# A change to a kernel

A Trainium2 kernel in Tile. Each change is traced through the code before it is run; then its result is given, and at the end why.

## The inputs

From the reference program:

~~~python
D_MODEL = 2048
BATCH = 1
SEQ = 256
DEPTH = 1
D_MIX = D_MODEL
LRU_WIDTH = D_MIX // 2
CONF_WIDTH = D_MIX - LRU_WIDTH
LRU_HEADS = 8
LRU_HEAD_DIM = LRU_WIDTH // LRU_HEADS
LRU_CONV_WIDTH = 4
LRU_C = 8.0
CONF_GROUPS = 8
CONF_KERNEL = 31
IN_COLS = 2 * LRU_WIDTH + 2 * CONF_WIDTH
PEER_HEADS = 8
PEER_N_KEYS = 128
PEER_N_EXPERTS = PEER_N_KEYS * PEER_N_KEYS
PEER_TOPK = 16
PEER_QUERY_DIM = 256
PEER_HALF = PEER_QUERY_DIM // 2
PEER_BLOCK = 128
N_MOD = 6
EPS = 1e-6
kernel_name = "hymba_rglru_conformer_peer_block"
_drawn_inputs = setup_inputs
def setup_inputs(seed: int = 0) -> dict:
    key = jax.random.key(seed)
    ks = jax.random.split(key, 26)
    f32 = jnp.float32
    nrm = lambda k, shape, s: jax.random.normal(k, shape, f32) * s
    gain = lambda k, n: 1.0 + 0.02 * jax.random.normal(k, (DEPTH, n), f32)
    u_a = jax.random.uniform(ks[14], (DEPTH, LRU_WIDTH), f32, 0.9, 0.999)
    s_l = u_a ** (1.0 / LRU_C)
    lru_lambda = jnp.log(s_l) - jnp.log1p(-s_l)
    return {
        "x": jax.random.normal(ks[0], (BATCH, SEQ, D_MODEL), f32),
        "c": jax.random.normal(ks[1], (BATCH, D_MODEL), f32),
        "w_mod": nrm(ks[2], (DEPTH, D_MODEL, N_MOD * D_MODEL), 0.2 * D_MODEL ** -0.5),
        "b_mod": nrm(ks[3], (DEPTH, N_MOD * D_MODEL), 0.02),
        "g_pre_mix": gain(ks[4], D_MODEL),
        "g_post_mix": gain(ks[5], D_MODEL),
        "g_pre_ffn": gain(ks[6], D_MODEL),
        "g_post_ffn": gain(ks[7], D_MODEL),
        "w_in": nrm(ks[8], (DEPTH, D_MODEL, IN_COLS), D_MODEL ** -0.5),
        "lru_conv_w": nrm(ks[9], (DEPTH, LRU_CONV_WIDTH, LRU_WIDTH), LRU_CONV_WIDTH ** -0.5),
        "lru_conv_b": nrm(ks[10], (DEPTH, LRU_WIDTH), 0.02),
        "lru_wa": nrm(ks[11], (DEPTH, LRU_HEADS, LRU_HEAD_DIM, LRU_HEAD_DIM), LRU_HEAD_DIM ** -0.5),
        "lru_ba": nrm(ks[12], (DEPTH, LRU_WIDTH), 0.02),
        "lru_wx": nrm(ks[13], (DEPTH, LRU_HEADS, LRU_HEAD_DIM, LRU_HEAD_DIM), LRU_HEAD_DIM ** -0.5),
        "lru_bx": nrm(ks[15], (DEPTH, LRU_WIDTH), 0.02),
        "lru_lambda": lru_lambda,
        "conf_dw_w": nrm(ks[16], (DEPTH, CONF_KERNEL, CONF_WIDTH), CONF_KERNEL ** -0.5),
        "conf_dw_b": nrm(ks[17], (DEPTH, CONF_WIDTH), 0.02),
        "conf_ln_g": gain(ks[18], CONF_WIDTH),
        "conf_ln_b": nrm(ks[19], (DEPTH, CONF_WIDTH), 0.02),
        "w_out": nrm(ks[20], (DEPTH, D_MIX, D_MODEL), D_MIX ** -0.5),
        "peer_wq": nrm(ks[21], (DEPTH, D_MODEL, PEER_HEADS * PEER_QUERY_DIM), D_MODEL ** -0.5),
        "peer_subkeys": nrm(ks[22], (DEPTH, PEER_HEADS, 2, PEER_N_KEYS, PEER_HALF), PEER_HALF ** -0.5),
        "peer_u": nrm(ks[23], (DEPTH, PEER_N_EXPERTS, D_MODEL), D_MODEL ** -0.5),
        "peer_v": nrm(ks[24], (DEPTH, PEER_N_EXPERTS, D_MODEL), PEER_HEADS ** -0.5),
    }
def setup_inputs(seed=0):
    import zlib
    import numpy as np
    out = dict(_drawn_inputs(seed))
    spreads = {}
    factors = {'g_pre_mix': 7.232,
     'g_post_mix': 6.913,
     'g_pre_ffn': 2.962,
     'g_post_ffn': 36.622,
     'lru_conv_b': 4.052,
     'lru_ba': 8.0,
     'lru_bx': 8.0,
     'conf_dw_b': 16.348,
     'conf_ln_g': 27.63,
     'conf_ln_b': 24.458}
    for name, (base, spread) in spreads.items():
        noise = np.random.default_rng([zlib.crc32(name.encode()), seed]).standard_normal(out[name].shape)
        drawn = base * np.exp(spread * noise) if base else spread * noise
        out[name] = __import__('jax').numpy.asarray(drawn.astype(out[name].dtype))
    for name, factor in factors.items():
        out[name] = (out[name] * factor).astype(out[name].dtype)
    return out
~~~

## The kernel

This version passes the check below. Parts that the changes do not touch are left out, as marked.

~~~python
import itertools
import numpy as np
from contextlib import ExitStack
import concourse.bass as bass
import concourse.bacc as bacc
import concourse.tile as tile
from concourse import mybir
from concourse.bass_utils import run_bass_kernel_spmd
F32 = mybir.dt.float32
F32R = mybir.dt.float32r
I32 = mybir.dt.int32
U32 = mybir.dt.uint32
BF = mybir.dt.bfloat16
AF = mybir.ActivationFunctionType
OP = mybir.AluOpType
PSUM = bass.MemoryType.PSUM
DRAM = bass.MemoryType.DRAM
T = 256
D = 2048
KT = D // 128
W = 1024
CT = W // 128
CK = 31
LK = 4
NH = 8
NK = 128
TOPK = 16
NE = NK * NK
EPS = 1e-6
HP = 120
HPV = 40
NU = 16
DMAF = 1.0
LAG = 3
DOTS = 3
SLACK = 0
UG = 2
EG = 2
COLR = 48
BURST = 1
AHEAD = 10
RB = 8
QPARTS = ((0, 6), (6, 12), (12, 16))
MANV = {mybir.EngineType.DVE}
RKB = 28
CHUNK = 4
WLAG = 5
KB = ((0, 3), (3, 6), (6, 9), (9, 12), (12, 14), (14, 16))
PRH = 1000
BST = (0,)
MIT = (1, 1, 0)
NPP = 1
NMISC = 2
GM = ("11010110", "11010110", "00111100", "10110010")
HPW = 0
VLAG = 3
KSPL = 6
TLAG = 3
XUF = 4
ORDER = 1
WO = (1, 0)
MSTEP = (1, 0)
NFIRST = 10
NACC = 5
DU = 1536
KU = DU // 128
GU = D - DU
KSL = (6, 6, 4)
DV = 1536
GV = D - DV
UPARTS = ((0, 6), (6, 12))
PCOLS = {}
# ... lines 73 to 79 left out
NPC = _n
def build(nc, tc, A, stop=None):
    ctx = ExitStack()
    pool = lambda name, bufs=1, **kw: tc.tile_pool(name=name, bufs=bufs, **kw)
    keep = ctx.enter_context(pool("keep"))
    dram = ctx.enter_context(pool("dram", space=DRAM))
    def split(h, l, src, eng=None):
        nc.scalar.activation(h, src, AF.Copy)
        (eng or nc.vector).tensor_tensor(l, src, h, op=OP.subtract)
    ident = keep.tile([128, 128], F32, name="ident")
    iot = keep.tile([128, 128], F32, name="iot")
    identr = keep.tile([128, 128], F32R, name="identr")
    ipart = keep.tile([128, 1], F32, name="ipart")
    npart = keep.tile([128, 1], F32, name="npart")
    epsc = keep.tile([128, 1], F32, name="epsc")
    sel = keep.tile([128, 1], F32, name="sel")
    g2col = keep.tile([128, KT], F32, name="g2col")
    modc = keep.tile([128, 6, KT], F32, name="modc")
    bmc = keep.tile([128, 6 * KT], F32, name="bmc")
    gpf = keep.tile([128, KT], F32, name="gpf")
    cs32 = keep.tile([128, KT, 32], F32, name="cs32")
    ei = keep.tile([128, 2, NK], I32, name="ei")
    gt = keep.tile([128, 2, NK], F32, name="gt")
    tab = keep.tile([128, 1], F32, name="tab")
    actg = keep.tile([128, 2, NK], F32, name="actg")
# ... lines 105 to 113 left out
    x1t = dram.tile([128, KT, T], F32, name="x1t")
    x1d = dram.tile([2, 128, D], F32, name="x1d")
    cold = dram.tile([2, 128, NK], BF, name="cold")
    g2d = dram.tile([KT, 128], F32, name="g2d")
    R = ctx.enter_context(pool("rf")).tile([128, RKB * 256], F32, name="R")
    slots = ctx.enter_context(pool("rh"))
    def slot(tag, kb, dt=F32):
        return slots.tile([128, kb * 256], dt, tag=tag, name=f"s{tag}")
    def view(v, shape, dt):
        if dt != F32 and dt != F32R:
            v = v.bitcast(dt)
        if len(shape) == 2:
            v = v.rearrange("p (a b) -> p a b", b=shape[1])
        elif len(shape) == 3:
            v = v.rearrange("p (a b c) -> p a b c", b=shape[1], c=shape[2])
        return v
    class Area:
        def __init__(self, a, b, of=None):
            self.at, self.end, self.of = int(a * 256), int(b * 256), R if of is None else of
        def t(self, *shape, dt=F32):
            n = int(np.prod(shape)) * mybir.dt.size(dt) // 4
            v = self.of[:, self.at:self.at + n]
            self.at += n
            assert self.at <= self.end, (self.at / 256, self.end / 256)
            return view(v, shape, dt)
        def ring(self, n, *shape, dt=F32):
            return Ring([self.t(*shape, dt=dt) for _ in range(n)])
    class Ring:
        def __init__(self, aps):
            self.aps = aps
            self.n = 0
        def __call__(self):
            self.n += 1
            return self.aps[(self.n - 1) % len(self.aps)]
    kc = lambda v: v.rearrange("p (k c) -> p k c", c=128)
    hp = [[slot(f"{x}{i}", n, F32R).rearrange("p (k t) -> p k t", t=T) for i, n in enumerate(KSL)] for x in "hl"]
    hcol = lambda x, k: hp[x][min(k // KSL[0], 2)][:, k - KSL[0] * min(k // KSL[0], 2), :]
    hH = lambda k: hcol(0, k)
    hL = lambda k: hcol(1, k)
    p1 = ExitStack()
    p1p = p1.enter_context(pool("p1"))
    PF = Area(0, 76, p1p.tile([128, 76 * 256], F32, name="PF"))
    PR = Area(0, 52, p1p.tile([128, 52 * 256], F32R, name="PR"))
    sb = Area(0, 12, slot("b", 12, F32R))
    wring = PF.ring(3, 4, 512)
    fring = PF.ring(4, KT // 2, 128)
    Hring = Ring([PR.t(8, 128) for i in range(3)] + [sb.t(8, 128)])
    Lring = Ring([PR.t(8, 128) for i in range(2)] + [sb.t(8, 128) for i in range(2)])
    yH, yL = PR.t(KT, T), PR.t(KT, T)
    xT = PF.t(KT, T)
    xn = yT = PF.t(KT, T)
    zc = yT[:, CT:, :]
    spare = [[v[:, a:a + 4, :].rearrange("p a b -> p (a b)").rearrange("p (k c) -> p k c", c=128) for a in at]
             for v, at in ((yH, (8, 12)), (yL, (8, 12)))]
    zrow = PF.t(512, dt=BF)[:1]
    nc.gpsimd.memset(zrow, 0.0)
    ar = Area(0, RKB)
    prm = ar.t(NPC)
    onesD = ar.t(128)
    onesW = ar.t(128)
    csil, a1, g1, a2 = (ar.t(KT) for _ in range(4))
    sp4 = ar.t(CT)
    spt = [ar.t(CT) for _ in range(5)]
    tr_ = lambda n, *sh: ar.ring(n, *sh)
    modsR = tr_(1, 512)
    sqR, rsR = tr_(2, T), tr_(2, T)
    wdw = ar.t(CK * CT)
    hba = ar.t(2, CT)
    mx = ar.t(T)
    xlR, sgR, lwR, rR, giR = (tr_(2, T) for _ in range(5))
    omR, rcR, avR = (Ring([PF.t(T)]), Ring([PF.t(T)]), Ring([PF.t(T)]))
    xpR = tr_(2, T + LK - 1)
    zR = tr_(3, T + CK - 1)
    zs = ar.t(T)
    psA = ExitStack()
    pp = psA.enter_context(pool("pp", NPP, space=PSUM))
    pacc = psA.enter_context(pool("pacc", NACC, space=PSUM))
    pmisc = psA.enter_context(pool("pmisc", NMISC, space=PSUM))
    with tc.high_priority(offset=PRH):
        nc.sync.dma_start(prm, A["prm"])
    def col(name, i=None):
        a, b = PCOLS[name]
        return prm[:, a:b] if i is None else prm[:, a + i:a + i + 1]
    nc.vector.memset(onesD, 1.0 / D)
    nc.vector.memset(onesW, 1.0 / W)
# ... lines 199 to 206 left out
    misc = lambda: pmisc.tile([128, 512], F32, name="misc")
    accum = lambda: pacc.tile([128, T], F32, name="acc")
    pick = lambda v: v.rearrange("p (j q) -> p j q", q=4)
    def modchunk(m, j):
        ps = pp.tile([128, 512], F32, name="modps")
        for a in range(4):
            t = wring()
            with tc.high_priority(offset=HP):
                nc.sync.dma_start(t, wm[a * 512:a * 512 + 512, m * D + j * 512:m * D + j * 512 + 512]
                                 .rearrange("(g p) n -> p g n", p=128))
            for g in range(4):
                nc.tensor.matmul(ps[32 * g:32 * g + 32, :], cs32[:, 4 * a + g, :], t[:, g, :], start=a == 0, stop=a == 3,
                                 tile_position=(0, 32 * g))
            if a < 3:
                yield
        s = modsR()
        nc.scalar.activation(s, ps, AF.Copy)
        tp = misc()
        for q in range(4):
            nc.tensor.matmul(tp[:, q:q + 1], s[:, 128 * q:128 * q + 128], sel, start=True, stop=True)
        nc.vector.tensor_tensor(modc[:, m, 4 * j:4 * j + 4], tp[:, :4], bmc[:, m * KT + 4 * j:m * KT + 4 * j + 4],
                                op=OP.add)
        yield
    def modfull(m, new, misc, ring, st, n, dma, k0=0, k1=KT):
        ps = new()
        for a in range(0, D, n):
            for k in range(k0, k1):
                t = ring()
                with tc.high_priority(offset=HP):
                    dma.dma_start(t.rearrange("p (g c) -> p g c", g=4),
                                  wm[k * 128:(k + 1) * 128, m * D:m * D + D]
                                  .rearrange("p (g c) -> p g c", g=4)[:, :, a // 4:(a + n) // 4])
                for g in range(4):
                    nc.tensor.matmul(ps[32 * g:32 * g + 32, a // 4:(a + n) // 4], cs32[:, k, :],
                                     t[:, g * n // 4:(g + 1) * n // 4], start=k == k0, stop=k == k1 - 1,
                                     tile_position=(0, 32 * g))
                if k < k1 - 1 or a + n < D:
                    yield
        s = st()
        nc.scalar.activation(s, ps, AF.Copy)
        tp = misc()
        for q in range(4):
            nc.tensor.transpose(tp[:, 128 * q:128 * q + 128], s[:, 128 * q:128 * q + 128], ident)
        nc.vector.tensor_tensor(pick(modc[:, m, :]), tp.rearrange("p (q j r) -> p j q r", q=4, r=32)[:, :, :, 0],
                                pick(bmc[:, m * KT:m * KT + KT] if k0 == 0 else modc[:, m, :]), op=OP.add)
        yield
    def inv_rms(ms):
        r = rsR()
        nc.scalar.activation(r, ms, AF.Sqrt, bias=epsc)
        nc.vector.reciprocal(r, r)
        return r
    def meansq(src, ones, n):
        ps = misc()
        for k in range(n):
            sq = sqR()
            nc.scalar.activation(sq, src(k), AF.Square)
            nc.tensor.matmul(ps[:, :T], ones, sq, start=k == 0, stop=k == n - 1)
        return ps[:, :T]
    for q in range(4):
        with tc.high_priority(offset=PRH):
            nc.sync.dma_start(xT[:, 4 * q:4 * q + 4, :], A["xT"][:, 4 * q:4 * q + 4, :])
    ms = meansq(lambda k: xT[:, k, :], onesD, KT)
    nc.scalar.activation(mx, ms, AF.Copy)
    rstd = inv_rms(ms)
    for q in range(4):
# ... lines 272 to 291 left out
    def hchunk(j):
        sl = slice(4 * j, 4 * j + 4)
        nc.vector.scalar_tensor_tensor(a1[:, sl], modc[:, 1, sl], 1.0, col("g_pre_mix")[:, sl], op0=OP.add, op1=OP.mult)
        for k in range(4 * j, 4 * j + 4):
            nc.vector.tensor_scalar(xn[:, k, :], xn[:, k, :], a1[:, k:k + 1], modc[:, 0, k:k + 1], op0=OP.mult, op1=OP.add)
            split(hH(k), hL(k), xn[:, k, :])
    KH = KT // 2
    def slab(ps, src, k0, k1, rh, rl, first, last):
        n = k1 - k0
        w, h, l = (x()[:, :n, :] for x in (fring, Hring, Lring))
        with tc.high_priority(offset=HP):
            nc.sync.dma_start(w, src[:, k0:k1, :])
            split(h, l, w)
        for k in range(k0, k1):
            nc.tensor.matmul(ps, h[:, k - k0, :], rh(k), start=first and k == k0, stop=False)
            nc.tensor.matmul(ps, h[:, k - k0, :], rl(k), start=False, stop=False)
        for k in range(k0, k1):
            nc.tensor.matmul(ps, l[:, k - k0, :], rh(k), start=False, stop=last and k == k1 - 1)
    def slab32(ps, src, k0, k1, rhs, first, last):
        w = fring()[:, :k1 - k0, :]
        with tc.high_priority(offset=HP):
            nc.sync.dma_start(w, src[:, k0:k1, :])
        for k in range(k0, k1):
            nc.tensor.matmul(ps, w[:, k - k0, :], rhs(k), start=first and k == k0, stop=last and k == k1 - 1)
    mring = lambda: wring().rearrange("p a b -> p (a b)")
    mods = itertools.chain(*(modfull(m, lambda: pp.tile([128, 512], F32, name="modps"), misc, mring, modsR, D, nc.sync)
                             for m in (2, 4, 3)))
    def modstep(n=1):
        for _ in range(n):
            next(mods, None)
    begun = {}
    def begin(j, i):
        ct = (3, 2, 0, 1)[i % 4] * CT + i // 4
        if j == 0:
            if i % 2 == 0:
                begun[ct] = pacc.tile([128, 512], F32, name="acc")
                nc.tensor.matmul(begun[ct], zrow[:, :128], zrow, start=True, stop=False)
            else:
                begun[ct] = begun[ct - CT if i % 4 == 3 else ct + CT]
        slab(begun[ct][:, i % 2 * T:i % 2 * T + T], A["w_in"][ct], 4 * j, 4 * j + 4, hH, hL, False, j == 3 and i % 2 == 1)
# ... lines 332 to 342 left out
        r.aps = r.aps + more
# ... lines 344 to 347 left out
    def proj(ct):
        if ct in begun:
            i = ct // CT % 2
            return begun.pop(ct)[:, (1 - i if ct >= 2 * CT else i) * T:][:, :T]
        ps = accum()
        for a in range(2):
            if a:
                slab(ps, A["w_in"][ct], KH, KT, hH, hL, False, True)
            else:
                slab32(ps, A["w_in"][ct], 0, KH, lambda k: xn[:, k, :], True, False)
            modstep(next(mcount))
        return ps
# ... lines 360 to 393 left out
        ps = misc()
# ... lines 395 to 415 left out
    def confln():
        ps = misc()
        nc.tensor.matmul(ps[:, :T], onesW, zs, start=True, stop=True)
        mu = rsR()
        nc.scalar.activation(mu, ps[:, :T], AF.Copy)
        for c in range(CT):
            nc.vector.tensor_tensor(zc[:, c, :], zc[:, c, :], mu, op=OP.subtract)
        rs = inv_rms(meansq(lambda k: zc[:, k, :], onesW, CT))
        for c in range(CT):
            nc.vector.tensor_tensor(zc[:, c, :], zc[:, c, :], rs, op=OP.mult)
            nc.scalar.activation(zc[:, c, :], zc[:, c, :], AF.Silu, bias=col("conf_ln_b", c), scale=col("conf_ln_g", c))
            split(yH[:, CT + c, :], yL[:, CT + c, :], zc[:, c, :])
# ... lines 428 to 440 left out
        r.aps = [v for v in r.aps if not any(v is w for w in more)]
# ... lines 442 to 444 left out
    sums = [xlR(), xlR(), omR()]
    prR = Ring([rcR(), avR()])
    last = []
    GO = 4
# ... lines 449 to 468 left out
    for i, ps in enumerate((pst[0][:, :T], pst[1][:, :T], pst[1][:, T:])):
        nc.tensor.matmul(ps, onesD, sums[i], start=True, stop=False)
        nc.tensor.matmul(ps, onesD, last[i], start=False, stop=True)
    mod2 = modfull(5, lambda: pp.tile([128, 512], F32, name="modps"), misc,
                   lambda: wring().rearrange("p a b -> p (a b)"), modsR, D, nc.sync, 0, KSPL)
    bc = lambda v, n: v[:, None, :].to_broadcast([128, n, T])
    def addy(a, b):
        s = (slice(None), slice(a, b))
        nc.vector.tensor_tensor(yT[s], yT[s], bc(ry, b - a), op=OP.mult)
        nc.vector.tensor_tensor(xT[s], yT[s], xT[s], op=OP.add)
    def norm(a, b):
        s = (slice(None), slice(a, b))
        i = min(a // KSL[0], 2)
        p = (slice(None), slice(a - i * KSL[0], b - i * KSL[0]))
        nc.vector.tensor_tensor(yT[s], xT[s], bc(rx, b - a), op=OP.mult)
        for k in range(a, b):
            nc.scalar.activation(yT[:, k, :], yT[:, k, :], AF.Identity, scale=a2[:, k:k + 1], bias=modc[:, 3, k:k + 1])
        nc.scalar.activation(hp[0][i][p], yT[s], AF.Copy)
    def low(a, b):
        s = (slice(None), slice(a, b))
        i = min(a // KSL[0], 2)
        p = (slice(None), slice(a - i * KSL[0], b - i * KSL[0]))
        nc.vector.tensor_tensor(hp[1][i][p], yT[s], hp[0][i][p], op=OP.subtract)
# ... lines 492 to 529 left out
    HB = (GU + 511) // 512
    ph2 = psB.enter_context(pool("ph2", space=PSUM))
    pacc = psB.enter_context(pool("paccB", 5 - HB, space=PSUM))
    pmisc = psB.enter_context(pool("pmiscB", 1, space=PSUM))
    h2n = ph2.tile([128, 2, 512 * HB], F32, name="h2n")
# ... lines 535 to 538 left out
    S = ctx.enter_context(pool("sp")).tile([128, NK // RB, T, RB], F32, name="S")
    Sf = S.rearrange("p b t r -> p (b t r)")
    def srow(r):
        return S[:, r // RB, :, r % RB]
    def flat(a, n):
        return Sf[:, a * T:(a + n) * T]
    def rows(a, n):
        return flat(a, n).rearrange("p (a b) -> p a b", b=T)
    UW = UPARTS[0][1]
    ua = Area(0, RKB - 9)
    sb = Area(0, 12, slot("b", 12, F32R))
    uHr = sb.ring(2, UW, 128)
    uLr = sb.ring(2, UW, 128)
# ... lines 552 to 556 left out
    jkR = ua.ring(2, 60)
    csR, piR, pfR, exR, nmR = (ua.ring(2, TOPK, dt=d) for d in (F32, U32, F32, F32, F32))
    tk1 = ua.at / 256
    ufR = Area(RKB - 9, RKB).ring(3, UW * 128)
    guS = [ua.t(GU) for _ in range(int((ua.end - ua.at) // GU))]
    sub = kc(flat(0, 8))
    qring = Ring([rows(8, 2), rows(10, 2)])
    nc.sync.dma_start(sub, A["sub"])
    units = []
    ef = actg
    dve = lambda n, ap=0, w=1.0: 69 + n * w / 0.96 + 61 * ap
    def topk(h, tt, s0):
        v, ix = vR(), ixR()
        for step in range(5):
            for a in range(2):
# ... lines 572 to 577 left out
                elif step == 3:
                    nc.vector.max(v[:, a, 8:16], s0[:, a, :])
                else:
                    nc.vector.max_index(ix[:, a, 8:16], v[:, a, 8:16], s0[:, a, :])
                yield dve(NK)
        xf = xfR()
        nc.scalar.activation(xf[:, 0, :], ix[:, 0, :], AF.Copy, scale=float(NK))
        nc.scalar.activation(xf[:, 1, :], ix[:, 1, :], AF.Copy)
        cd, ce = cdR(), ceR()
        for o, src in ((cd, v), (ce, xf)):
            nc.scalar.activation(o[:, 0:16], src[:, 1, :], AF.Identity, bias=src[:, 0, 0:1])
            nc.vector.tensor_tensor(o[:, 16:40].rearrange("p (i j) -> p i j", j=8),
                                    src[:, 0, 1:4, None].to_broadcast([128, 3, 8]),
                                    src[:, 1:2, 0:8].to_broadcast([128, 3, 8]), op=OP.add)
            nc.vector.tensor_tensor(o[:, 40:52].rearrange("p (i j) -> p i j", j=3),
                                    src[:, 0, 4:8, None].to_broadcast([128, 4, 3]),
                                    src[:, 1:2, 0:3].to_broadcast([128, 4, 3]), op=OP.add)
            nc.scalar.activation(o[:, 52:60], src[:, 0, 8:16], AF.Identity, bias=src[:, 1, 0:1])
            yield 2 * dve(24)
        cs, pi, pf = csR(), piR(), pfR()
        nc.vector.max(cs[:, 0:8], cd)
        yield dve(60)
        nc.vector.max_index(pi[:, 0:8], cs[:, 0:8], cd)
        yield dve(60)
        nc.vector.match_replace(cd, cs[:, 0:8], cd, -3.0e38)
        yield dve(60)
        nc.vector.max(cs[:, 8:16], cd)
        yield dve(60)
        nc.vector.max_index(pi[:, 8:16], cs[:, 8:16], cd)
        yield dve(60)
        nc.scalar.activation(pf, pi, AF.Copy)
        nm, ex = nmR(), exR()
        o = h * TOPK
        nc.scalar.activation(nm[:, 0:1], cs[:, 0:1], AF.Copy, scale=-1.0)
        nc.scalar.activation(ex, cs, AF.Exp, bias=nm[:, 0:1], accum_out=nm[:, 1:2])
        yield 0
        for k in range(TOPK):
            nc.vector.scalar_tensor_tensor(jkR(), iot[:, :60], pf[:, k:k + 1], ce, op0=OP.is_equal, op1=OP.mult,
                                           accum_out=ef[:, tt, o + k:o + k + 1])
            if k % 2:
                yield 2 * dve(60, 1)
        nc.vector.reciprocal(nm[:, 2:3], nm[:, 1:2])
        nc.scalar.activation(gt[:, tt, o:o + TOPK], ex, AF.Copy, scale=nm[:, 2:3])
        units.extend((tt, o + k) for k in range(TOPK))
        yield dve(8)
    asked = [False]
    tops, free, dots, gone, lent, late = [], list(guS), [], [], {}, []
    clock = [0, 0.0, 0.0]
    def whole(tt, s_):
        nc.vector.tensor_copy(ei[:, tt, s_:s_ + EG], ef[:, tt, s_:s_ + EG])
        clock[1] -= dve(EG)
    def gathers():
        while free and units and clock[2] > 0:
            clock[2] -= GU * 512 / 360
            g = free.pop(0)
            tt, s_ = units.pop(0)
            if s_ % EG == 0 and not asked[0]:
                whole(tt, s_)
            nc.gpsimd.indirect_dma_start(out=g, out_offset=None, in_=A["ug"],
                                         in_offset=bass.IndirectOffsetOnAxis(ap=ei[:, tt, s_:s_ + 1], axis=0))
            dots.append((g, tt, s_, clock[0]))
    def dot():
        g, tt, s_, _ = dots.pop(0)
        nc.vector.scalar_tensor_tensor(gjR(), g, 1.0, h2n[:, tt, :GU], op0=OP.mult, op1=OP.mult,
                                       accum_out=actg[:, tt, s_:s_ + 1])
        if not any(g is x for x in gone):
            free.append(g)
        return dve(GU)
    def retire(r):
        for at in [x for x in lent if r <= x - x % RB < r + AHEAD]:
            g = lent.pop(at)
            gone.append(g)
            free[:] = [f for f in free if f is not g]
            late.append((at - at % RB, g))
        for x in [x for x in late if x[0] <= r]:
            late.remove(x)
            while any(d[0] is x[1] for d in dots):
                dot()
    def lend(at):
        lent[at] = flat(at, UG)[:, :GU]
        free.append(lent[at])
    def fill(ns, load, pe):
        clock[0] += 1
        clock[1] += ns
        clock[2] = min(clock[2] + (pe - load) * DMAF, BURST * GU * 512 / 360)
        gathers()
        while clock[1] > 0:
            if tops and tops[0][0] + TLAG <= clock[0] and (clock[0] % DOTS or not (dots and dots[0][3] + LAG <= clock[0])):
                t = tops.pop(0)
                try:
                    clock[1] -= next(t[1])
                    tops.insert(min(1, len(tops)), t)
                except StopIteration:
                    gathers()
            elif dots and dots[0][3] + LAG <= clock[0]:
                clock[1] -= dot()
                gathers()
            else:
                clock[1] = 0.0
    def finish():
        for t in tops.pop(0)[1]:
            clock[1] -= t
        gathers()
    def piece(ps, src, k0, k1, end, late=False):
        n = (k1 - k0) * 128
        w = kc(ufR()[:, :n])
        uh, ul = uHr(), uLr()
        with tc.high_priority(offset=HP):
            nc.sync.dma_start(w, src[:, k0:k1, :])
            split(uh[:, :k1 - k0], ul[:, :k1 - k0], w)
        for k in range(k0, k1):
            nc.tensor.matmul(ps, uh[:, k - k0, :], hH(k), start=k == 0, stop=False)
            if not late:
                nc.tensor.matmul(ps, uh[:, k - k0, :], hL(k), start=False, stop=False)
        for k in range(k0, k1):
            nc.tensor.matmul(ps, ul[:, k - k0, :], hH(k), start=False, stop=k == end - 1)
        for k in range(k0, k1 if late else k0):
            nc.tensor.matmul(ps, uh[:, k - k0, :], hL(k), start=False, stop=False)
    def room(k0, k1):
        n = (k1 - k0) * 128
        fill((k1 - k0) * 327 - dve(n) + SLACK, n * 512 / 360, (k1 - k0) * 327)
    urows = list(range(NK // 2, NK)) + list(range(NK // 2))
    state = {}
    def upiece():
        if "parts" not in state or not state["parts"]:
            state["r"] = r = urows.pop(0)
            state["parts"] = list(UPARTS)
            state["ps"] = accum()
            retire(r)
            if r == 60 - 3 * XUF - 4:
                ufR.aps = [v for v in ufR.aps if not any(v is w for w in more)] + last
        r, ps = state["r"], state["ps"]
        k0, k1 = state["parts"].pop(0)
        piece(ps, A["ud"][r], k0, k1, KU)
        if k1 == KU:
            nc.scalar.activation(srow(r), ps, AF.Copy)
        room(k0, k1)
    for at in list(range(12, 60 - 3 * XUF - UG, UG)) + list(range(102, 129 - UG, UG)):
        lend(at)
    more = [flat(60 - 3 * i - 3, 3) for i in range(XUF)]
    with tc.manual_schedule(engines={mybir.EngineType.DVE}):
        for h in range(NH):
            if h != 1:
                n = 4 if h == 0 else 2
                cols = [accum() for _ in range(n)]
                for k0, k1 in QPARTS:
                    for a in range(n):
                        piece(cols[a], A["wq"][2 * h + a], k0, k1, KT, h == 0 and k0 == 0)
                        room(k0, k1)
                qss = [qring() for _ in range(n // 2)]
                for a in range(n):
                    nc.scalar.activation(qss[a // 2][:, a % 2, :], cols[a], AF.Copy)
            qs = qss.pop(0)
            if h == 0:
                nc.scalar.activation(tab, qs[:, 0, :1], AF.Exp, scale=0.0)
            if h == 0:
                ufR.aps = ufR.aps + more
            for tt in range(2):
                ps = misc()
                for a in range(2):
                    nc.tensor.matmul(ps[:, 128 * a:128 * a + 128], qs[:, a, tt * 128:tt * 128 + 128],
                                     sub[:, 2 * h + a, :], start=True, stop=True)
                while len(tops) >= 2:
                    finish()
                sc = scR()
                nc.scalar.activation(sc, ps[:, :256].rearrange("p (a b) -> p a b", a=2), AF.Copy)
                tops.append((clock[0], topk(h, tt, sc)))
            for _ in range(NU):
                upiece()
        while tops:
            upiece()
    e2 = ei.rearrange("p a b -> p (a b)")
    ci, c16 = flat(60, 1).bitcast(I32), flat(61, 1).bitcast(BF)[:, :2 * NK]
    def columns():
        for tt, s_ in units:
            if s_ % EG == 0:
                whole(tt, s_)
        nc.vector.tensor_scalar(ci, e2, NK - 1, None, op0=OP.bitwise_and)
        nc.vector.tensor_copy(c16, ci)
        for tt in range(2):
            nc.sync.dma_start(cold[tt], c16[:, tt * 128:tt * 128 + 128])
    xa = Area(tk0, tk1)
    last = xa.ring(int(xa.end - xa.at) // (UW * 128), UW * 128).aps
    with tc.manual_schedule(engines={mybir.EngineType.DVE}):
        while urows or state["parts"]:
            if not asked[0] and (not units or urows[:1] == [COLR]):
                columns()
                asked[0] = True
            upiece()
        while dots or units:
            clock[2] = 1e9
            gathers()
            dot()
    ta = Area(10, 16)
    trs = [ta.t(4, 128) for _ in range(2)]
    ra = Area(16, 19)
    ri, rf, cf = ra.t(2 * NK, dt=I32), ra.t(2 * NK), ra.t(2 * NK)
    nc.vector.tensor_scalar(ri, e2, 7, None, op0=OP.logical_shift_right)
    nc.vector.tensor_copy(rf, ri)
    nc.vector.tensor_scalar(ri, e2, NK - 1, None, op0=OP.bitwise_and)
    nc.vector.tensor_copy(cf, ri)
    for tt in range(2):
        sl = slice(tt * 128, tt * 128 + 128)
        for a, b, srcs in ((0, 3, (rf[:, sl], cf[:, sl], gt[:, tt, :])), (3, 4, (actg[:, tt, :],))):
            ps = misc()
            for i, src in enumerate(srcs):
                nc.tensor.transpose(ps[:, 128 * i:128 * i + 128], src, ident)
            nc.scalar.activation(trs[tt][:, a:b, :], ps[:, :128 * (b - a)].rearrange("p (a b) -> p a b", b=128), AF.Copy)
    nc.scalar.activation(tab, gt[:, 1, NK - 1:], AF.Gelu_apprx_tanh)
    psB.close()
    psM = ExitStack()
    pm = psM.enter_context(pool("pm", space=PSUM))
    pp = psM.enter_context(pool("ppM", space=PSUM))
    pG = psM.enter_context(pool("pG", 3, space=PSUM))
    pW = psM.enter_context(pool("pW", 3, space=PSUM))
    va = Area(0, 10)
    wn = va.t(2, NK)
    og = va.t(2, GV)
    jk2 = va.t(128, dt=BF)
    ss = [va.t(4) for _ in range(2)]
    AtR = Area(0, 4, slot("l2", 4)).ring(8, 128)
    xa = Area(10, RKB)
    vfR = Ring([xa.t(DV) for _ in range(3)][::-1])
    BtR = Area(0, 6, slot("h0", 6)).ring(3, 4, 128)
    ba = Area(0, 6, slot("h1", 6))
    wts = [[ba.t(128) for _ in range(3)] for tt in range(2)]
    TG = 4
    rawR = Ring(ta.ring(2, TG, NK, dt=BF).aps + ba.ring(3, TG, NK, dt=BF).aps)
    cbR = Ring(Area(0, 4, slot("h2", 4, F32R)).ring(2, TG, NK).aps + Area(0, 12, slot("b", 12, F32R)).ring(6, TG, NK).aps)
    la = [Area(0, 6, slot(x, 6)) for x in ("l0", "l1")]
    mr = Ring([x.t(1024) for x in la])
    xiR = Ring([x.t(4, 128) for x in la])
    xoR = Ring([og[:, i, :] for i in range(2)])
    def turn():
        for tt in range(2):
            for q in range(0, KT, 4):
                xi, xo = xiR(), xoR()
                nc.sync.dma_start(xi, x1t[:, q:q + 4, tt * 128:tt * 128 + 128])
                ps = pm.tile([128, 512], F32, name="pm")
                for i in range(4):
                    nc.tensor.transpose(ps[:, 128 * i:128 * i + 128], xi[:, i, :], ident)
                nc.scalar.activation(xo, ps, AF.Copy)
                nc.sync.dma_start(x1d[tt, :, 128 * q:128 * q + 512], xo)
                yield
    turns = turn()
    mst = va.t(512)
    mods = modfull(5, lambda: pp.tile([128, 512], F32, name="modps"), lambda: pm.tile([128, 512], F32, name="pm"), mr,
                   lambda: mst, 1024, nc.sync, KSPL)
    NG = 2 * NK // TG
    cbs, Gs = {}, {}
    at = lambda g: (g * TG // NK, g * TG % NK)
    def onehot(g):
        tt, c0 = at(g)
        raw, cb = rawR(), cbR()
        cbs[g] = cb
        nc.sync.dma_start(raw, cold[tt, c0:c0 + TG, :].rearrange("t s -> (t s)")[None, :]
                          .to_broadcast([128, TG * NK]).rearrange("p (t s) -> p t s", t=TG))
        nc.scalar.activation(cb, raw, AF.Abs, bias=npart)
        nc.scalar.activation(cb, cb.bitcast(F32), AF.Relu, scale=-1.0, bias=1.0)
    def scores(g):
        cb = cbs.pop(g)
        G = pG.tile([128, TG, 128], F32, name="G")
        Gs[g] = G
        for i in range(TG):
            nc.tensor.matmul(G[:, i, :].rearrange("p (b r) -> p b r", r=RB), cb[:, i, :].bitcast(F32),
                             S[:, :, TG * g + i, :], start=True, stop=True)
    def choose(g, i):
        tt, c0 = at(g)
        tl = c0 + i
        nc.vector.scalar_tensor_tensor(jk2, iot, trs[tt][:, 0, tl:tl + 1], Gs[g][:, i, :], op0=OP.is_equal, op1=OP.mult,
                                       accum_out=wts[tt][0][:, tl:tl + 1])
    def gated(g, last):
        tt, c1 = at(g)
        tr, (aT, ge, wT) = trs[tt], wts[tt]
        sl = slice(c1 + TG - CHUNK * TG, c1 + TG)
        if last:
            nc.vector.tensor_tensor(wT[:, sl], ge[:, sl], tr[:, 2, sl], op=OP.mult)
        else:
            nc.vector.tensor_tensor(aT[:, sl], aT[:, sl], tr[:, 3, sl], op=OP.add)
            nc.scalar.activation(ge[:, sl], aT[:, sl], AF.Gelu_apprx_tanh)
    Wps = {}
    def sides(g):
        tt, b = at(g)
        Bt = BtR()
        Wps[g] = Bt, pW.tile([128, TG, 128], F32, name="W")
        for i in range(TG):
            eng = nc.vector if g >= NG - WLAG + 1 and i % 2 else nc.gpsimd
            eng.tensor_scalar(Bt[:, i, :], iot, trs[tt][:, 1, b + i:b + i + 1], None, op0=OP.is_equal)
    def weigh(g, i):
        tt, b = at(g)
        At, (Bt, Wp) = AtR(), Wps[g]
        nc.vector.tensor_scalar(At, iot, trs[tt][:, 0, b + i:b + i + 1], wts[tt][2][:, b + i:b + i + 1], op0=OP.is_equal,
                                op1=OP.mult)
        nc.tensor.matmul(Wp[:, i, :], Bt[:, i, :], At, start=True, stop=True)
    def put(g):
        Wp = Wps.pop(g)[1]
        nc.scalar.activation(S[:, :, TG * g:TG * g + TG, :], Wp.rearrange("p t (b r) -> p b t r", r=RB), AF.Copy)
    for g in range(3):
        onehot(g)
    with tc.manual_schedule(engines={mybir.EngineType.DVE, mybir.EngineType.PE}):
        scores(0)
        for n in range(NG + WLAG):
# ... lines 880 to 883 left out
            if n >= WLAG:
                sides(n - WLAG)
            for i in range(TG):
                if n < NG:
                    choose(n, i)
                if n >= WLAG:
                    weigh(n - WLAG, i)
            if n >= WLAG:
                put(n - WLAG)
            if n % CHUNK == CHUNK - 1 and n < NG:
                gated(n, False)
            if n % CHUNK == 0 and 0 < n <= NG:
                gated(n - 1, True)
            if n >= 5 and n % 5 < 2:
                next(mods, None)
            if n % 7 == 6:
                next(turns, None)
        for tt in range(2):
            ps = pm.tile([128, 512], F32, name="pm")
            nc.tensor.transpose(ps[:, :128], wts[tt][2], ident)
            nc.vector.tensor_copy(wn[:, tt, :], ps[:, :128])
    for _ in mods:
        pass
    nc.vector.tensor_tensor(g2col, modc[:, 5, :], gpf, op=OP.mult)
    ps = pm.tile([128, 512], F32, name="pm")
    nc.tensor.transpose(ps[:KT, :128], g2col, ident)
    nc.scalar.activation(mst[:KT, :128], ps[:KT, :128], AF.Copy)
    nc.sync.dma_start(g2d, mst[:KT, :128])
    psM.close()
    vctx = ExitStack()
    pm = vctx.enter_context(pool("pmV", space=PSUM))
    out = [[vctx.enter_context(pool(f"po{i}{n}", space=PSUM)).tile([128, 512], F32, name=f"o{i}{n}")
            for n in range(DV // 512)] for i in range(2)]
    units = [(tt, s_) for tt in range(2) for s_ in range(NK)]
    sb = Area(0, 12, slot("b", 12, F32R))
    vHr = Ring([slot("l0", 6, F32R), sb.t(DV), slot("h0", 6, F32R)])
    vLr = Ring([slot("l1", 6, F32R), slot("h1", 6, F32R)])
    WR = sb.ring(3, 2, T)
    def wsplit(r, a=0, b=T):
        ww = WR() if a == 0 else wlast.pop(0)
        if b < T:
            wlast.append(ww)
        with tc.high_priority(offset=HPV):
            split(ww[:, 0, a:b], ww[:, 1, a:b], srow(r)[:, a:b])
        return ww[:, 0, :], ww[:, 1, :]
    wlast = []
    gvs, asked = [v for x in ("h2", "l2") for v in Area(0, 4, slot(x, 4)).ring(2, GV).aps], []
    def vgather():
        tt, s_ = units.pop(0)
        g = gvs.pop(0)
        nc.gpsimd.indirect_dma_start(out=g, out_offset=None, in_=A["vg"],
                                     in_offset=bass.IndirectOffsetOnAxis(ap=ei[:, tt, s_:s_ + 1], axis=0))
        asked.append((g, tt, s_))
    def vadd():
        g, tt, s_ = asked.pop(0)
        if s_ == 0:
            nc.vector.tensor_scalar(og[:, tt, :], g, wn[:, tt, s_:s_ + 1], None, op0=OP.mult)
        else:
            nc.vector.scalar_tensor_tensor(og[:, tt, :], g, wn[:, tt, s_:s_ + 1], og[:, tt, :], op0=OP.mult, op1=OP.add)
        gvs.append(g)
    g2r = flat(16, 8)
    x1 = [flat(24 + 8 * tt, 8) for tt in range(2)]
    def vload(r, eng=None):
        v, vh, vl = vfR(), vHr(), vLr()
        with tc.high_priority(offset=HPV):
            nc.sync.dma_start(v, A["vd"][r])
            split(vh, vl, v, eng)
        return vh, vl
    def vmul(r, w, v, tts=(0, 1), ns=range(DV // 512)):
        (wh, wl), (vh, vl) = w, v
        for a, b in ((wh, vh), (wl, vh), (wh, vl)):
            for tt in tts:
                for n in ns:
                    nc.tensor.matmul(out[tt][n], a[:, tt * 128:tt * 128 + 128],
                                     b[:, 512 * n:512 * n + 512], start=r == 0 and a is wh and b is vh,
                                     stop=r == NK - 1 and b is vl)
    vs = [vload(r) for r in range(2)]
    with tc.high_priority(offset=HPW):
        ws = [wsplit(r, 0, 128) for r in range(2)]
        for r in range(2):
            vmul(r, ws[r], vs[r], (0,))
    with tc.manual_schedule(engines=MANV):
        for r in range(2):
            wsplit(r, 128)
        wnext = wsplit(2)
        for r in range(NK):
            if r < 2:
                vmul(r, ws[r], vs[r], (1,))
            else:
                v, w = vload(r), wnext
                if r < NK - 1:
                    wnext = wsplit(r + 1)
                if r < NK - 2:
                    vmul(r, w, v)
                else:
                    vs[r - NK], ws[r - NK] = v, w
                if r == NK - 1:
                    for tt in range(2):
                        for n in range(DV // 512):
                            for i in range(2):
                                vmul(r - 1 + i, ws[i], vs[i], (tt,), (n,))
            if r == 48:
                nc.sync.dma_start(g2r, g2d.rearrange("k c -> (k c)")[None, :].to_broadcast([128, D]))
                for tt in range(2):
                    nc.sync.dma_start(x1[tt], x1d[tt])
            if r == 8:
                nc.scalar.activation(tab, w[0][:, :1].bitcast(F32), AF.Sqrt, scale=0.0, bias=epsc)
            if r % RB == RB - 1 and r < 16:
                gvs.extend(flat(r - RB + 1 + i, 2)[:, :GV] for i in range(0, RB, 2))
            for _ in range(0 if r < VLAG else 3 if r < 3 * VLAG else 2):
                if asked:
                    vadd()
            while gvs and units and r < NK - 1:
                vgather()
    assert not units and not asked
    with tc.manual_schedule(engines=MANV):
        for tt in range(2):
            y = flat(48 + 8 * tt, 8)
            s = ss[tt]
            nc.scalar.activation(y[:, DV:], og[:, tt, :], AF.Square, accum_out=s[:, 3:4])
            for n in range(3):
                c = slice(512 * n, 512 * n + 512)
# ... lines 1006 to 1010 left out
            for n in (3, 0, 1, 2):
                c = slice(512 * n, 512 * n + 512)
                src = out[tt][n] if c.stop <= DV else og[:, tt, :]
                add = nc.vector.tensor_tensor if tt and n < 3 else nc.gpsimd.tensor_tensor
                if tt and n == 3:
                    nc.scalar.activation(y[:, c], src, AF.Copy, scale=s[:, 3:4])
                    nc.gpsimd.tensor_tensor(y[:, c], y[:, c], g2r[:, c], op=OP.mult)
                else:
                    nc.vector.scalar_tensor_tensor(y[:, c], src, s[:, 3:4], g2r[:, c], op0=OP.mult, op1=OP.mult)
                add(y[:, c], y[:, c], x1[tt][:, c], op=OP.add)
                nc.sync.dma_start(A["out"][tt * 128:tt * 128 + 128, c], y[:, c])
    vctx.close()
    ctx.close()
def arrays(i):
    c_ = np.ascontiguousarray
    def cols(v):
        return v.reshape(-1, 128).T
    def slabs(w):
        n = w.shape[1] // 128
        return c_(w.reshape(w.shape[0] // 128, 128, n, 128).transpose(2, 1, 0, 3))
    prm = np.concatenate([cols(i[n][0]) if i[n][0].ndim == 1 else cols(i[n][0].reshape(-1)) for n in PCOLS], axis=1)
    return {
        "prm": c_(prm),
# ... lines 1034 to 1039 left out
        "sub": c_(i["peer_subkeys"][0].reshape(2 * NH, NK, 128).transpose(2, 0, 1)),
        "ud": c_(i["peer_u"][0][:, :DU].reshape(NK, NK, KU, 128).transpose(0, 3, 2, 1)),
        "ug": c_(i["peer_u"][0][:, DU:]),
        "vd": c_(i["peer_v"][0][:, :DV].reshape(NK, NK, DV)),
        "vg": c_(i["peer_v"][0][:, DV:]),
    }
def kernel(**inputs):
    arrs = arrays({k: np.asarray(v) for k, v in inputs.items()})
    nc = bacc.Bacc("TRN2", target_bir_lowering=False, num_devices=1)
    A = {k: nc.dram_tensor(f"in_{k}_dram", v.shape, F32, kind="ExternalInput").ap() for k, v in arrs.items()}
    A["out"] = nc.dram_tensor("out_0_dram", (T, D), F32, kind="ExternalOutput").ap()
    with tile.TileContext(nc) as tc:
        build(nc, tc, A)
    res = run_bass_kernel_spmd(nc, [{f"in_{k}_dram": v for k, v in arrs.items()}], core_ids=[0])
    return np.asarray(res.results[0]["out_0_dram"]).reshape(1, T, D)
~~~

## The check

Each version is built for the chip and then run in the instruction-level simulator with its race detector on. The run must end, and the outputs must be finite and agree with the reference within bounds. A version can fail by a data race, a semaphore race, a deadlock, NaN or inf, wrong values, a read of memory that it has not written, or a refusal by the build. The simulator fills memory that was never written with NaN and refuses most reads of bytes that still belong to an earlier tile. Tile gives a tile its slot at its first write; tiles of one tag take their slots in the order in which the code first writes them, while other ready work may be reordered; a deadlock over slots is found when the kernel is built. The race detector takes semaphore waits and drains, with what follows from them, as order. Queue order serves between TensorE's matmuls and transposes, except in the row-tile case below; on another engine it does not order a compute instruction's write after an earlier compute instruction's read, whatever the distance. It also counts as data races, when nothing orders them, two engines on one PSUM bank and 32-partition quadrant, reads included; two matmuls from different row tiles of one tiling mode into one bank and quadrant; and two Pool instructions in which different Q7 cores both read or both write the same 16 partitions, the cores being counted from each operand's start partition. A wait on an engine's compute instruction covers its earlier compute instructions. Most reads of SBUF or PSUM bytes last written under another tensor's name are refused, padding included.

## Change 1, to the kernel above

~~~diff
--- before.py
+++ after.py
@@ -146,10 +146,12 @@
             self.n += 1
             return self.aps[(self.n - 1) % len(self.aps)]
     kc = lambda v: v.rearrange("p (k c) -> p k c", c=128)
-    hp = [[slot(f"{x}{i}", n, F32R).rearrange("p (k t) -> p k t", t=T) for i, n in enumerate(KSL)] for x in "hl"]
+    hb = [slot(f"c{i}", 2 * n, F32R).rearrange("p (k a t) -> p k a t", a=2, t=T) for i, n in enumerate(KSL)]
+    hp = [[v[:, :, a, :] for v in hb] for a in range(2)]
     hcol = lambda x, k: hp[x][min(k // KSL[0], 2)][:, k - KSL[0] * min(k // KSL[0], 2), :]
     hH = lambda k: hcol(0, k)
     hL = lambda k: hcol(1, k)
+    hHL = lambda k: hb[min(k // KSL[0], 2)][:, k - KSL[0] * min(k // KSL[0], 2)].rearrange("p a t -> p (a t)")
     p1 = ExitStack()
     p1p = p1.enter_context(pool("p1"))
     PF = Area(0, 76, p1p.tile([128, 76 * 256], F32, name="PF"))
@@ -678,6 +680,17 @@
         for t in tops.pop(0)[1]:
             clock[1] -= t
         gathers()
+    def pair(ps, src, k0, k1, end):
+        n = (k1 - k0) * 128
+        w = kc(ufR()[:, :n])
+        uh, ul = uHr(), uLr()
+        with tc.high_priority(offset=HP):
+            nc.sync.dma_start(w, src[:, k0:k1, :])
+            split(uh[:, :k1 - k0], ul[:, :k1 - k0], w)
+        for k in range(k0, k1):
+            nc.tensor.matmul(ps, uh[:, k - k0, :], hHL(k), start=k == 0, stop=False)
+        for k in range(k0, k1):
+            nc.tensor.matmul(ps[:, :T], ul[:, k - k0, :], hH(k), start=False, stop=k == end - 1)
     def piece(ps, src, k0, k1, end, late=False):
         n = (k1 - k0) * 128
         w = kc(ufR()[:, :n])
@@ -698,20 +711,34 @@
         fill((k1 - k0) * 327 - dve(n) + SLACK, n * 512 / 360, (k1 - k0) * 327)
     urows = list(range(NK // 2, NK)) + list(range(NK // 2))
     state = {}
+    sums = []
+    accum2 = lambda: pacc.tile([128, 2 * T], F32, name="acc")
+    def halves():
+        r, ps = sums.pop(0)
+        nc.scalar.activation(srow(r), ps[:, :T], AF.Copy)
+        nc.vector.tensor_tensor(srow(r), ps[:, T:], srow(r), op=OP.add)
+        clock[1] -= dve(T)
     def upiece():
         if "parts" not in state or not state["parts"]:
             state["r"] = r = urows.pop(0)
             state["parts"] = list(UPARTS)
-            state["ps"] = accum()
+            state["ps"] = accum() if r >= NK // 2 else accum2()
             retire(r)
             if r == 60 - 3 * XUF - 4:
                 ufR.aps = [v for v in ufR.aps if not any(v is w for w in more)] + last
         r, ps = state["r"], state["ps"]
         k0, k1 = state["parts"].pop(0)
-        piece(ps, A["ud"][r], k0, k1, KU)
-        if k1 == KU:
-            nc.scalar.activation(srow(r), ps, AF.Copy)
+        if r >= NK // 2:
+            piece(ps, A["ud"][r], k0, k1, KU)
+            if k1 == KU:
+                nc.scalar.activation(srow(r), ps, AF.Copy)
+        else:
+            pair(ps, A["ud"][r], k0, k1, KU)
+            if k1 == KU:
+                sums.append((r, ps))
         room(k0, k1)
+        if len(sums) > 1 or sums and not urows and not state["parts"]:
+            halves()
     for at in list(range(12, 60 - 3 * XUF - UG, UG)) + list(range(102, 129 - UG, UG)):
         lend(at)
     more = [flat(60 - 3 * i - 3, 3) for i in range(XUF)]
@@ -795,16 +822,17 @@
     og = va.t(2, GV)
     jk2 = va.t(128, dt=BF)
     ss = [va.t(4) for _ in range(2)]
-    AtR = Area(0, 4, slot("l2", 4)).ring(8, 128)
+    c0, c1, c2 = (slot(f"c{i}", 2 * n) for i, n in enumerate(KSL))
+    AtR = Area(0, 4, c2).ring(8, 128)
     xa = Area(10, RKB)
     vfR = Ring([xa.t(DV) for _ in range(3)][::-1])
-    BtR = Area(0, 6, slot("h0", 6)).ring(3, 4, 128)
-    ba = Area(0, 6, slot("h1", 6))
+    BtR = Area(0, 6, c0).ring(3, 4, 128)
+    ba = Area(6, 12, c0)
     wts = [[ba.t(128) for _ in range(3)] for tt in range(2)]
     TG = 4
     rawR = Ring(ta.ring(2, TG, NK, dt=BF).aps + ba.ring(3, TG, NK, dt=BF).aps)
-    cbR = Ring(Area(0, 4, slot("h2", 4, F32R)).ring(2, TG, NK).aps + Area(0, 12, slot("b", 12, F32R)).ring(6, TG, NK).aps)
-    la = [Area(0, 6, slot(x, 6)) for x in ("l0", "l1")]
+    cbR = Ring(Area(4, 8, c2).ring(2, TG, NK).aps + Area(0, 12, slot("b", 12, F32R)).ring(6, TG, NK).aps)
+    la = [Area(a, a + 6, c1) for a in (0, 6)]
     mr = Ring([x.t(1024) for x in la])
     xiR = Ring([x.t(4, 128) for x in la])
     xoR = Ring([og[:, i, :] for i in range(2)])
@@ -916,8 +944,9 @@
             for n in range(DV // 512)] for i in range(2)]
     units = [(tt, s_) for tt in range(2) for s_ in range(NK)]
     sb = Area(0, 12, slot("b", 12, F32R))
-    vHr = Ring([slot("l0", 6, F32R), sb.t(DV), slot("h0", 6, F32R)])
-    vLr = Ring([slot("l1", 6, F32R), slot("h1", 6, F32R)])
+    c1, c0 = (Area(0, 12, slot(x, 12, F32R)) for x in ("c1", "c0"))
+    vHr = Ring([c1.t(DV), sb.t(DV), c0.t(DV)])
+    vLr = Ring([c1.t(DV), c0.t(DV)])
     WR = sb.ring(3, 2, T)
     def wsplit(r, a=0, b=T):
         ww = WR() if a == 0 else wlast.pop(0)
@@ -927,7 +956,7 @@
             split(ww[:, 0, a:b], ww[:, 1, a:b], srow(r)[:, a:b])
         return ww[:, 0, :], ww[:, 1, :]
     wlast = []
-    gvs, asked = [v for x in ("h2", "l2") for v in Area(0, 4, slot(x, 4)).ring(2, GV).aps], []
+    gvs, asked = Area(0, 8, slot("c2", 8)).ring(4, GV).aps, []
     def vgather():
         tt, s_ = units.pop(0)
         g = gvs.pop(0)
~~~

### Trace

1. The diff, in order.
 - `hb`: tags c0, c1, c2 of 12, 12 and 8 KiB replace h0–h2 and l0–l2. `hp` becomes strided views and `hHL` is a 512-wide view.
 - `pair`: a 512-column matmul into `ps`, then a low-part matmul into `ps[:, :T]`.
 - `sums` is rebound; `accum2` and `halves` are new. `halves` does an ACT copy, then a DVE add into `srow(r)`.
 - `upiece`: rows below 64 use `pair` and defer the evacuation through `sums`.
 - The middle phase takes AtR, BtR, wts, raw, cb, mr and xi from c0, c1 and c2.
 - The last phase takes vHr, vLr and gvs from the same tags.

2. Slot sizes. `slot` takes kb*256 floats. For c0, 2*6 KiB is 3072 floats, which is 6*2*256, so the rearrange fits; c2 is 2048 = 4*2*256. The old tags summed to 32 KiB and so do the new ones. Growth is zero.

3. Does `hHL` form one legal moving operand? `hb[i][:, k']` is [128, 2, 256] with steps 256 and 1, so it merges to 512 contiguous F32R elements. The page on TensorE in the Trainium skill allows 128×512 moving, and 512 fp32 outputs fill one 2 KiB bank. For k = 11, min(11//6, 2) = 1 and k' = 5, inside c1. `hH` and `hL` are the a = 0 and a = 1 halves, written by `norm` and `low` under the same tile. It is legal.

4. Do the accumulation flags keep the sum? For row 0, k = 0 issues `start=True` over all 512 columns, which clears and sets the whole bank. Later `uh` matmuls add to both halves: the left holds uh·hH and the right uh·hL. The `ul` matmuls add to the left. Nothing restarts the bank, and the second piece begins at k0 = 6 with start False. The right half never gets `stop=True`; the page on PSUM says that flag has no effect on the chip, and `begin` likewise leaves a half without its own stop in code that passes. The sum is complete.

5. PSUM slots. The pool `paccB` has 5 − HB = 4 buffers, with HB = 1 since GU = 512. [128, 256] and [128, 512] tiles named "acc" each take one bank. Deferral keeps `ps` of row r until the end of row r+1, so about two tiles are live beside none from the query projection, since rows below 64 start after 8 heads × 16 pieces = 128 pieces = 64 rows. Four slots suffice without a cycle.

6. Do ACT and DVE collide on that bank in `halves`? ACT reads `ps[:, :T]` and writes `srow(r)`; the DVE reads `ps[:, T:]` and that same `srow(r)`. The read of `srow(r)` makes the DVE wait for ACT, so the two accesses of the bank are ordered. The DVE has one PSUM tensor input and one in SBUF, which is legal.

7. Does the later write of `srow(r)` break lending? `retire(r)` flushes dots on blocks starting at or below r before row r begins, and the ring `more` (flats 42 to 60) is dropped at r = 38. A later write only moves further after those reads. The use of `flat(60, 1)` and `flat(61, 1)` by `columns` comes at COLR = 48, before rows 56 to 63 are written. Order holds.

8. Is every row evacuated? The trigger is `if len(sums) > 1 or sums and not urows and not state["parts"]: halves()`, a single call.
 - Row 0, second piece: sums = [0], length 1, `urows` non-empty, so no call.
 - Row 1, second piece: sums = [0, 1], one call pops 0, leaving [1].
 - Row 31: [30, 31], pops 30, leaving [31].
 - Row 62: [61, 62], pops 61, leaving [62].
 - Row 63, first piece: `urows` is empty, but `state["parts"]` still holds (6, 12), and length is 1, so no call.
 - Row 63, second piece: parts empty, append gives [62, 63]. The condition is true and `halves()` pops index 0, row 62. Row 63 stays in `sums`.

9. Does anything run it again? The loop is `while urows or state["parts"]`; both are empty, so it ends. The following loop `while dots or units` calls only `gathers` and `dot`. No later printed line calls `halves`. So `srow(63)` never receives its scores.

10. What do the bytes of row 63 hold? `srow(63)` is `S[:, 7, :, 7]`, floats 56*256 + 8t + 7 for t = 0 to 255, spanning flats 56 to 64. `more` covers flats up to 60, `ci` flat 60, and `c16` the first 128 floats of flat 61. The lent buffers are at 12 to 40 and 102 upward. Rows 56 to 62 write only r%8 = 0 to 6. From flat 61.5, t ≥ 176, no printed line writes index 7 under the name S. Lines 552–556 are left out and are not relied upon. The S pool opens after the 76 + 52 KiB of p1, and S itself is 128*256 floats, 128 KiB; those bytes are either fresh or an earlier tile's.

11. Who reads them? `scores(g)` uses `S[:, :, TG * g + i, :]` as the moving operand, all 16 blocks and all 8 r, so row 63 included. At g = 0, t = 0 to 3 meets leftover weight data from `more`, finite but wrong. At g = 44, t = 176, the matmul reads floats never written under S. `put` for a group overwrites S only WLAG groups later, so it does not fill t = 176 before `scores` reads it.

12. Remaining places. wts 768 + raw 768 = 1536 floats fit `Area(6, 12, c0)`; BtR takes 1536, AtR 1024 and cb 1024, la 1024 + 512 each. The V areas take 1536 twice, and gvs 4*512 = 2048. `cb` from c2 is F32, and `cb.bitcast(F32)` is unchanged in meaning. The new c0, c1 and c2 tiles are first written after all uses of the preceding generation in code, including the 8 steps of `turns` (n = 6, 13, … 62 gives nine calls) and `for _ in mods`. The rebound `sums` has its earlier printed use before it. These close.

13. Weighing. The one fault found is the row left in `sums`. It holds on every schedule. Wrong finite scores appear for small t, but those show only at the output comparison, while the read at t = 176 stops the run or brings in NaN first. The forecast is a read of memory not written under S's name; wrong values is the alternative if unseen lines happened to write those bytes.

Verdict before the run: it reads memory that it has not written, or goes out of bounds (chance of passing: 3 in 100).

### Result

The version read memory that it had not written, or went out of bounds.

~~~text
RuntimeError: Attempt to read data for sbuf tensor S_3832 (id: 29) accessed memory that's potentially conflicting with
  - PF_102 (line 157, 
~~~

## Trying a fix

Steps 8 to 11 found this fault. The refused read is of S_3832, in the part of `srow(63)` never written under the name S; PF_102 (line 157) is the earlier tile whose bytes lie there. The repair must empty `sums` after the last row.

~~~diff
--- before.py
+++ after.py
@@ -738,5 +738,5 @@
                 sums.append((r, ps))
         room(k0, k1)
-        if len(sums) > 1 or sums and not urows and not state["parts"]:
+        while len(sums) > 1 or sums and not urows and not state["parts"]:
             halves()
     for at in list(range(12, 60 - 3 * XUF - UG, UG)) + list(range(102, 129 - UG, UG)):
~~~

After the last piece, `sums` goes from [62, 63] to [63] to empty, so all 64 paired rows reach S. Earlier calls still leave one row pending, so at most two accumulators are live in four slots. The added DVE step depends only on matmuls and splits already issued. The remaining risk is a second fault in the reused c0, c1 and c2 areas, which the stopped run may not have reached. Chance of passing: 87 in 100.

The patched version passed the check.

The run confirms that the build and simulator accept the pairing with row 63 evacuated; the patched version was not run on a chip. The patch cures the fault and gives up nothing but the deferral of the final row, which has no successor. The forecast's "depends only on matmuls and splits already issued" is false: the DVE add also waits for the ACT copy in its own `halves()`.

## Why change 1 failed

The deciding rule is the check's refusal of bytes last written under another tensor's name, and the check's text states it. The lost row comes from the code. Before the change each row was copied to `srow(r)` in the same `upiece` call that finished it, so no list could still hold a row when the loop ended. A chip would be harmed too (not run): `choose` would take leftover bytes as scores for the experts in row 63.

The trace in hindsight. The forecast was right. Step 8 decided it, by running the single `halves()` call through row 63's second piece; steps 9 to 11 followed the lost row to the matmul that reads it. Those counts hold: 128 pieces make 64 rows, flat 61.5 is t = 176, and 176 / 4 is g = 44.

Some numbers beside them do not. With XUF = 4, `more` spans flats 48 to 60, where step 7 has 42, and it is dropped at r = 44, where step 7 has 38. The low lent buffers reach flat 46, where step 10 has 40. `srow(63)` begins at flat 56, and none of these corrections changes what lies from there on when `scores` reads it, so the verdict stands. Step 10's words that no printed line writes index 7 from t = 176 hold only up to the read in `scores`, since `put` writes it later, as step 11 says.

Step 10 left open whether the bytes were fresh or an earlier tile's; the message settles that as the latter. It names no instruction, so g = 44 for the refused read stays likely. The patched version keeps the pairing, bank and tag changes and passed, which supports the closings in steps 2 to 7 and 12 in the simulator only, apart from the numbers corrected here.

To carry over. When a change defers an evacuation by one trip through a list, run the last trip by hand: count the entries appended against the pops made, and see whether the final one is drained before the loop ends and its bytes are read.
